# Software-pipelining the startup: input-block turns, splits and the lower-bound computation

A Trainium2 kernel in Tile, reviewed for correctness before it was run.

## The reference

~~~python
import math
import jax, jax.numpy as jnp
from jax import lax
import numpy as np
D_MODEL = 1024
BATCH = 1
SEQ = 1024
DEPTH = 2
N_A_LAYERS = DEPTH // 2
N_B_LAYERS = DEPTH - N_A_LAYERS
HG_HEADS = 8
HG_DIM = D_MODEL // HG_HEADS
HG_CHUNK = 32
SW_Q_HEADS = 16
SW_KV_HEADS = 4
SW_HEAD_DIM = D_MODEL // SW_Q_HEADS
SW_GROUP = SW_Q_HEADS // SW_KV_HEADS
SW_WINDOW = 128
REL_BUCKETS = 32
REL_MAX_DIST = 128
FFN_DIM = 2816
CONV_WIDTH = 3
ALPHA = (2.0 * DEPTH) ** 0.25
BETA = (8.0 * DEPTH) ** -0.25
LN_EPS = 1e-5
RMS_EPS = 1e-6
kernel_name = "yoco_hgrn2_swa_sink_convffn"
def layer_norm(x, g, b):
    xf = x.astype(jnp.float32)
    mu = xf.mean(-1, keepdims=True)
    var = jnp.square(xf - mu).mean(-1, keepdims=True)
    y = (xf - mu) * lax.rsqrt(var + LN_EPS) * g.astype(jnp.float32) + b.astype(jnp.float32)
    return y.astype(x.dtype)
def hgrn2_chunkwise(q, k, v, log_f):
    B, S, H, Dk = q.shape
    Dv = v.shape[-1]
    n = S // HG_CHUNK
    def chunks(a):
        return a.reshape(B, n, HG_CHUNK, H, a.shape[-1]).transpose(1, 0, 3, 2, 4)
    qc, kc, vc = chunks(q), chunks(k), chunks(v)
    bc = jnp.cumsum(chunks(log_f), axis=3)
    causal = jnp.tril(jnp.ones((HG_CHUNK, HG_CHUNK), dtype=bool))[:, :, None]
    def step(state, inp):
        q_, k_, v_, b_ = inp
        o_inter = jnp.einsum('bhtk,bhkv->bhtv', q_ * jnp.exp(b_), state)
        diff = b_[:, :, :, None, :] - b_[:, :, None, :, :]
        decay = jnp.where(causal, jnp.exp(jnp.minimum(diff, 0.0)), 0.0)
        scores = jnp.einsum('bhtsk,bhsk->bhts', q_[:, :, :, None, :] * decay, k_)
        o = o_inter + jnp.einsum('bhts,bhsv->bhtv', scores, v_)
        b_last = b_[:, :, -1, :]
        k_dec = k_ * jnp.exp(b_last[:, :, None, :] - b_)
        state = jnp.exp(b_last)[..., None] * state + jnp.einsum('bhsk,bhsv->bhkv', k_dec, v_)
        return state, o
    state0 = jnp.zeros((B, H, Dk, Dv), jnp.float32)
    _, o = lax.scan(step, state0, (qc, kc, vc, bc))
    return o.transpose(1, 0, 3, 2, 4).reshape(B, S, H, Dv)
def hgrn2_mixer(h, w_in, lower_bound, g_norm_w, w_out):
    B, S, D = h.shape
    q, f, i, g = jnp.split(h @ w_in, 4, axis=-1)
    def heads(a):
        return a.reshape(B, S, HG_HEADS, HG_DIM).astype(jnp.float32)
    lb = lower_bound.astype(jnp.float32).reshape(HG_HEADS, HG_DIM)
    fg = lb + (1.0 - lb) * jax.nn.sigmoid(heads(f))
    o = hgrn2_chunkwise(jax.nn.silu(heads(q)), 1.0 - fg, heads(i), jnp.log(fg))
    o = o * lax.rsqrt(jnp.mean(jnp.square(o), -1, keepdims=True) + RMS_EPS)
    o = o * g_norm_w.astype(jnp.float32) * jax.nn.silu(heads(g))
    return o.reshape(B, S, D).astype(h.dtype) @ w_out
def t5_causal_bucket(dist):
    exact = REL_BUCKETS // 2
    d = jnp.maximum(dist, 1).astype(jnp.float32)
    log_b = exact + (jnp.log(d / exact) / math.log(REL_MAX_DIST / exact)
                     * (REL_BUCKETS - exact)).astype(jnp.int32)
    return jnp.where(dist < exact, dist, jnp.minimum(log_b, REL_BUCKETS - 1))
def banded_bias_and_mask(rel_table, n_blocks):
    t = jnp.arange(SW_WINDOW)[:, None] + SW_WINDOW
    s = jnp.arange(2 * SW_WINDOW)[None, :]
    dist = t - s
    bias = rel_table[t5_causal_bucket(jnp.maximum(dist, 0))].transpose(2, 0, 1)
    band = (dist >= 0) & (dist < SW_WINDOW)
    has_prev = (jnp.arange(n_blocks) > 0)[:, None, None]
    mask = band[None] & (has_prev | (s >= SW_WINDOW)[None])
    return bias, mask
def swa_sink_mixer(h, k, v, w_q, sinks, bias, mask, w_out):
    B, S, D = h.shape
    nb = S // SW_WINDOW
    q = (h @ w_q).reshape(B, nb, SW_WINDOW, SW_KV_HEADS, SW_GROUP, SW_HEAD_DIM)
    def with_prev(a):
        ab = a.reshape(B, nb, SW_WINDOW, SW_KV_HEADS, SW_HEAD_DIM)
        prev = jnp.pad(ab, ((0, 0), (1, 0), (0, 0), (0, 0), (0, 0)))[:, :-1]
        return jnp.concatenate([prev, ab], axis=2)
    kk, vv = with_prev(k), with_prev(v)
    scale = SW_HEAD_DIM ** -0.5
    logits = jnp.einsum('bntgrd,bnsgd->bngrts', q, kk).astype(jnp.float32) * scale
    logits = logits + bias.astype(jnp.float32).reshape(SW_KV_HEADS, SW_GROUP, SW_WINDOW, 2 * SW_WINDOW)
    logits = jnp.where(mask[None, :, None, None], logits, -jnp.inf)
    sink = sinks.astype(jnp.float32).reshape(1, 1, SW_KV_HEADS, SW_GROUP, 1)
    m = jnp.maximum(logits.max(-1), sink)
    p = jnp.exp(logits - m[..., None])
    denom = p.sum(-1) + jnp.exp(sink - m)
    o = jnp.einsum('bngrts,bnsgd->bntgrd', p, vv.astype(jnp.float32))
    o = o / jnp.moveaxis(denom, -1, 2)[..., None]
    return o.reshape(B, S, D).astype(h.dtype) @ w_out
def conv_ffn(h, w_in, conv_w, conv_b, w_out):
    u = h @ w_in
    C = u.shape[-1]
    u = lax.conv_general_dilated(u, conv_w[:, None, :], window_strides=(1,),
                                 padding=[(CONV_WIDTH - 1, 0)],
                                 dimension_numbers=('NWC', 'WIO', 'NWC'),
                                 feature_group_count=C) + conv_b
    a, b = jnp.split(u, 2, axis=-1)
    return (jax.nn.silu(a) * b) @ w_out
def setup_inputs(seed: int = 0) -> dict:
    key = jax.random.key(seed)
    ks = jax.random.split(key, 24)
    D, F = D_MODEL, FFN_DIM
    kv_dim = SW_KV_HEADS * SW_HEAD_DIM
    nrm = jax.random.normal
    x = nrm(ks[0], (BATCH, SEQ, D), jnp.float32)
    hgrn_w_in = nrm(ks[1], (N_A_LAYERS, D, 4 * D), jnp.float32) * D ** -0.5
    hgrn_w_in = hgrn_w_in.at[..., 2 * D:3 * D].multiply(BETA)
    hgrn_lb_logits = nrm(ks[2], (N_A_LAYERS + 1, D), jnp.float32) * 0.5
    hgrn_gnorm_w = 1.0 + 0.02 * nrm(ks[3], (N_A_LAYERS, HG_DIM), jnp.float32)
    hgrn_w_out = nrm(ks[4], (N_A_LAYERS, D, D), jnp.float32) * D ** -0.5 * BETA
    swa_w_q = nrm(ks[5], (N_B_LAYERS, D, D), jnp.float32) * D ** -0.5
    swa_sinks = nrm(ks[6], (N_B_LAYERS, SW_Q_HEADS), jnp.float32) * 0.5
    swa_w_out = nrm(ks[7], (N_B_LAYERS, D, D), jnp.float32) * D ** -0.5 * BETA
    shared_w_kv = nrm(ks[8], (D, 2 * kv_dim), jnp.float32) * D ** -0.5
    shared_w_kv = shared_w_kv.at[:, kv_dim:].multiply(BETA)
    rel_bias = nrm(ks[9], (REL_BUCKETS, SW_Q_HEADS), jnp.float32) * 0.5
    ffn_w_in = nrm(ks[10], (DEPTH, D, 2 * F), jnp.float32) * D ** -0.5 * BETA
    ffn_conv_w = nrm(ks[11], (DEPTH, CONV_WIDTH, 2 * F), jnp.float32) * CONV_WIDTH ** -0.5
    ffn_conv_b = nrm(ks[12], (DEPTH, 2 * F), jnp.float32) * 0.02
    ffn_w_out = nrm(ks[13], (DEPTH, F, D), jnp.float32) * F ** -0.5 * BETA
    ln_mix_g = 1.0 + 0.02 * nrm(ks[14], (DEPTH, D), jnp.float32)
    ln_mix_b = 0.02 * nrm(ks[15], (DEPTH, D), jnp.float32)
    ln_ffn_g = 1.0 + 0.02 * nrm(ks[16], (DEPTH, D), jnp.float32)
    ln_ffn_b = 0.02 * nrm(ks[17], (DEPTH, D), jnp.float32)
    return {"x": x, "hgrn_w_in": hgrn_w_in, "hgrn_lb_logits": hgrn_lb_logits,
            "hgrn_gnorm_w": hgrn_gnorm_w, "hgrn_w_out": hgrn_w_out,
            "swa_w_q": swa_w_q, "swa_sinks": swa_sinks, "swa_w_out": swa_w_out,
            "shared_w_kv": shared_w_kv, "rel_bias": rel_bias,
            "ffn_w_in": ffn_w_in, "ffn_conv_w": ffn_conv_w, "ffn_conv_b": ffn_conv_b,
            "ffn_w_out": ffn_w_out, "ln_mix_g": ln_mix_g, "ln_mix_b": ln_mix_b,
            "ln_ffn_g": ln_ffn_g, "ln_ffn_b": ln_ffn_b}
def reference(x, hgrn_w_in, hgrn_lb_logits, hgrn_gnorm_w, hgrn_w_out,
              swa_w_q, swa_sinks, swa_w_out, shared_w_kv, rel_bias,
              ffn_w_in, ffn_conv_w, ffn_conv_b, ffn_w_out,
              ln_mix_g, ln_mix_b, ln_ffn_g, ln_ffn_b):
    B, S, D = x.shape
    n_blocks = S // SW_WINDOW
    lower_bounds = jnp.cumsum(jax.nn.softmax(hgrn_lb_logits.astype(jnp.float32), axis=0), axis=0)
    bias, mask = banded_bias_and_mask(rel_bias, n_blocks)
    h = x
    k_shared = v_shared = None
    for layer in range(DEPTH):
        if layer < N_A_LAYERS:
            mix = hgrn2_mixer(h, hgrn_w_in[layer], lower_bounds[layer],
                              hgrn_gnorm_w[layer], hgrn_w_out[layer])
        else:
            j = layer - N_A_LAYERS
            mix = swa_sink_mixer(h, k_shared, v_shared, swa_w_q[j], swa_sinks[j],
                                 bias, mask, swa_w_out[j])
        h = layer_norm(ALPHA * h + mix, ln_mix_g[layer], ln_mix_b[layer])
        ff = conv_ffn(h, ffn_w_in[layer], ffn_conv_w[layer], ffn_conv_b[layer], ffn_w_out[layer])
        h = layer_norm(ALPHA * h + ff, ln_ffn_g[layer], ln_ffn_b[layer])
        if layer == N_A_LAYERS - 1:
            k_flat, v_flat = jnp.split(h @ shared_w_kv, 2, axis=-1)
            k_shared = k_flat.reshape(B, S, SW_KV_HEADS, SW_HEAD_DIM)
            v_shared = v_flat.reshape(B, S, SW_KV_HEADS, SW_HEAD_DIM)
    return h
_drawn_inputs = setup_inputs
def setup_inputs(seed=0):
    import zlib
    import numpy as np
    out = dict(_drawn_inputs(seed))
    spreads = {}
    factors = {'hgrn_lb_logits': 4.483,
     'hgrn_gnorm_w': 25.717,
     'swa_sinks': 37.944,
     'rel_bias': 4.733,
     'ffn_conv_b': 8.0}
    for name, (base, spread) in spreads.items():
        noise = np.random.default_rng([zlib.crc32(name.encode()), seed]).standard_normal(out[name].shape)
        drawn = base * np.exp(spread * noise) if base else spread * noise
        out[name] = __import__('jax').numpy.asarray(drawn.astype(out[name].dtype))
    for name, factor in factors.items():
        out[name] = (out[name] * factor).astype(out[name].dtype)
    return out
~~~

## The kernel before

This version passed the check below.

Parts that the change does not touch are left out, as marked.

~~~python
from contextlib import ExitStack, nullcontext
import numpy as np
import concourse.bass as bass
import concourse.tile as tile
from concourse import mybir
from concourse._compat import with_exitstack
from concourse.masks import make_identity
F32 = mybir.dt.float32
F32R = mybir.dt.float32r
U8 = mybir.dt.uint8
AF = mybir.ActivationFunctionType
ALU = mybir.AluOpType
P = 128
S = 1024
D = 1024
NB = S // P
KC = D // P
BL = 32
NH = 8
FF = 2816
NF = FF // P
ALPHA = float(4.0 ** 0.25)
LN_EPS = 1e-5
RMS_EPS = 1e-6
FAR = 3.0e38
BUCKETS = (list(range(16)) + [16] * 3 + [17] * 2 + [18] * 3 + [19] * 3 + [20] * 4 + [21] * 4
# ... lines 27 to 45 left out
class Order:
# ... lines 47 to 53 left out
    def behind(self, us, least):
        return max(self.v - self.t + us, least)
    def spawn(self, gen, delay=0.0):
        task = [self.t + delay, gen]
        self.chains.append(task)
# ... lines 59 to 66 left out
    def later(self, delay, make):
        def one():
            make()
            yield 0.0
        return self.spawn(one(), delay)
    def tick(self):
        for task in sorted(self.chains, key=lambda k: k[0]):
            if task[0] <= self.t:
                self.step(task)
        while self.fill and self.v < self.t + 1.5 and self.fill():
            pass
    def finish(self, tasks):
        for task in tasks:
            while task[1] is not None:
                self.step(task)
@with_exitstack
def trunk(ctx: ExitStack, tc: tile.TileContext, a: dict, out: bass.AP):
    nc = tc.nc
    PS = bass.MemoryType.PSUM
    od = Order()
    EN = mybir.EngineType
    cp = ctx.enter_context(tc.tile_pool(name="cp", bufs=1))
    sm = ctx.enter_context(tc.tile_pool(name="sm", bufs=2))
    sp = ctx.enter_context(tc.tile_pool(name="sp", bufs=1))
    mmp = ctx.enter_context(tc.tile_pool(name="mmp", bufs=4, space=PS))
    axp = ctx.enter_context(tc.tile_pool(name="axp", bufs=2, space=PS))
    drp = ctx.enter_context(tc.tile_pool(name="drp", bufs=1, space=bass.MemoryType.DRAM))
    ident = cp.tile([P, P], F32, name="ident")
    nhalf = cp.tile([P, 1], F32, name="nhalf")
    par = cp.tile([P, 17], F32, name="par")
    cwt = cp.tile([P, 2, 4, 2 * NF], F32, name="cwt")
    lbt = cp.tile([P, 2, NH], F32, name="lbt")
    msk = cp.tile([P, 7 * BL + P], U8, name="msk")
    edge = cp.tile([P, 120], F32, name="edge")
    T = cp.tile([P, 2, KC, S], F32R, name="T")
    Y = cp.tile([P, 8, D], F32, name="Y")
    HL = cp.tile([P, 12, 1024], F32R, name="HL")
    rim = sp.tile([P, 32], F32, name="rim")
    h2d = drp.tile([P, 8, D], F32, name="h2d")
    ynd = drp.tile([P, 8, D], F32, name="ynd")
    gd = drp.tile([P, NF, S], F32, name="gd")
    rbd = drp.tile([16, 2 * P], F32, name="rbd")
    gd1 = drp.tile([2, D], F32, name="gd1")
    nc.gpsimd.dma_start(gd1, a["ln_mix_g"])
    bsd = [drp.tile([P, FF // 256, 2, D], F32, name=f"bsd{l}") for l in range(2)]
    def psmm():
        return mmp.tile([P, 512], F32, name="psmm")
    def psax():
        return axp.tile([P, 1024], F32, name="psax")
# ... lines 116 to 119 left out
    def raw_tail(pool):
        tail["raw"] = [pool.tile([P, 1024], F32, name=f"raw{i}") for i in range(3)]
# ... lines 122 to 177 left out
    def ln_half(tb, i):
        if tb not in half_stats:
            half_stats[tb] = sm.tile([P, 2, 6], F32, name="st", bufs=8)
        nc.vector.bn_stats(half_stats[tb][:, i, :], Y[:, tb, i * 512:(i + 1) * 512])
    def ln_stats(tb):
        st = half_stats.pop(tb)
        mv = sm.tile([P, 2], F32, name="mv")
        rs = sm.tile([P, 1], F32, name="rs")
        nc.vector.bn_aggr(mv, st)
        nc.vector.tensor_scalar(rs, mv[:, 1:2], 1.0, LN_EPS, op0=ALU.mult, op1=ALU.add)
        nc.gpsimd.tensor_tensor(rs, rs, nhalf, op=ALU.pow)
        return mv, rs
    def ln_affine(tb, rows, dst, n=1):
# ... lines 191 to 196 left out
        for hs in parts:
            nc.vector.scalar_tensor_tensor(y[:, hs], y[:, hs], rs, rows[1][:, hs], op0=ALU.mult, op1=ALU.add)
            nc.sync.dma_start(dst(hs), y[:, hs])
    def turn_block(tb):
        ps = psax()
        for kc in range(KC):
# ... lines 203 to 217 left out
    def ln_mid(tb):
        yield 11.0 if tb < 4 else 22.0
        turn_block(tb)
    def row_tiles(tiles, g, b):
        for r, v in zip(tiles, (g, b)):
# ... lines 223 to 244 left out
    def out_proj(us, begun, rows, resid, ff, ln):
# ... lines 246 to 250 left out
        for dh in range(2):
# ... lines 252 to 254 left out
            for tb in range(NB):
# ... lines 256 to 270 left out
                if dh == 1:
                    tasks.append(od.spawn(ln(tb)))
                    od.tick()
        return tasks
# ... lines 275 to 279 left out
    class Up:
        def __init__(self, l, pool, rx):
            self.l, self.rx = l, rx
            self.wv = a["ffn_w_in"][l].rearrange("(kc p) c -> p kc c", p=P)
            self.TX = pool.tile([P, 3, 2, 4, 512], F32R, name="TX")
# ... lines 285 to 353 left out
        def product(self, p, fc, ps):
            TX = self.TX
# ... lines 356 to 400 left out
        def run(self, ready, down):
            od.finish(ready[:4])
            tiles = [psax(), psax()]
            ax = [tiles[i % 2][:, i // 2 * 512:(i // 2 + 1) * 512] for i in range(4)]
            for (p, fc), ps in zip([(p, fc) for p in (4, 5) for fc in range(2)], ax):
                self.product(p, fc, ps)
            od.finish(ready[4:])
            mm = [psmm() for _ in range(4)]
            self.pairs = [mm, ax]
# ... lines 410 to 421 left out
            for fc in range(2, NF):
                if fc > 2:
                    self.weights(fc)
                for p in (1, 2, 6, 7, 4, 5, 3):
                    self.collect(p, fc, self.product(p, fc, banks[n % 8]))
                    n += 1
                    if fc == NF - 1 and p in (1, 6, 4):
                        down.ahead.append(down.operands(0, len(down.ahead)))
    class Down:
        H = NF // 2
        ORDER = [1, 2, 5, 6, 7, 3, 4]
        def __init__(self, l, raw):
            self.last = l == 1
            self.w, self.sums, self.tasks, self.ahead = a["ffn_w_out"][l], bsd[l], [], []
            self.raw = list(raw)
        def begin(self, pool, banks):
            self.banks = banks
            self.R = pool.tile([P, 2, self.H, 512], F32, name="R")
            n = len(self.ahead) % 3
            self.raw = self.raw[:3 - n] + [pool.tile([P, 1024], F32, name="rd")] + self.raw[3 - n:]
        def block_a(self, dst, k, ar, ac):
# ... lines 443 to 449 left out
        def operands(self, i, k):
            p = self.ORDER[i]
            R = self.R[:, :, k, :] if i > 1 else None
# ... lines 453 to 494 left out
        def evacuate(self, p, tb, ps, ln):
# ... lines 496 to 506 left out
            if p in (3, 4):
                task = ln(tb if p == 3 else tb + 4, self)
                if task is not None:
                    self.tasks.append(od.spawn(task))
        def product(self, i, ln):
            p, H = self.ORDER[i], self.H
            banks = self.banks[i % 2]
            hls, late = dict(enumerate(self.ahead)) if i == 0 else {}, H - (4 if p == 4 or self.last and p == 3 else 5)
            if self.last and p == 4:
                late = 0
            held = []
            steps = [(k, tb) for k in range(late) for tb in range(4)]
            for k, tb in steps + [(k, tb) for tb in range(4) for k in range(late, H)]:
                if k not in hls:
                    hls[k] = self.operands(i, k)
                hl = hls[k]
                mm3(banks[tb], lambda j: hl[:, j, 0, tb * P:(tb + 1) * P], lambda j: hl[:, j, 1, :],
                    k == 0, k == H - 1)
                od.tick()
                if k == H - 1:
                    if i < 2:
                        self.later.append(lambda p=p, tb=tb: self.evacuate(p, tb, banks[tb], ln))
                    elif p == 6 or self.last and p == 3:
                        held.append(tb)
                        if tb > 1:
                            self.evacuate(p, held.pop(0), banks[tb - 2], ln)
                    else:
                        self.evacuate(p, tb, banks[tb], ln)
                yield
            for tb in held:
                self.evacuate(p, tb, banks[tb], ln)
        def run(self, end_rows, ln):
            self.later = []
            residual = dict(zip(range(2, 40, 5), (0, 4, 1, 5, 2, 6, 3, 7)))
            for i in range(7):
                for n, _ in enumerate(self.product(i, ln)):
                    tb = residual.get(44 * i + n)
                    if tb is not None:
                        nc.sync.dma_start(Y[:, tb, :], ynd[:, tb, :])
                    if n % 4 == 3 and (i == 0 and n > 36 or i == 1 and n < 20 or i > 1) and self.later:
                        self.later.pop(0)()
                    if i == 5 and n == 20 and end_rows is not None:
                        row_tiles([self.free_rows(j) for j in range(2)], *end_rows)
            return self.tasks
        def free_rows(self, j):
            return self.R[:, 0, 2 * j:2 * j + 2, :].rearrange("p a n -> p (a n)")
    x = a["x"][0]
    w_in = a["hgrn_w_in"][0]
    w_iv = w_in.rearrange("(p kc) c -> p kc c", p=P)
    hgrn_pool = tc.tile_pool(name="hp", bufs=1, reuse_waits="tile")
    with tc.tile_pool(name="t", bufs=1, reuse_waits="tile") as raws, hgrn_pool as hp:
        raw_tail(raws)
        def ig_load(h, u):
            return load(lambda r: [(r.rearrange("p (k g c) -> p k g c", k=4, g=2)[:, :, g, :],
                                    w_iv[:, 4 * u:4 * u + 4, (2 + g) * D + h * P:(2 + g) * D + (h + 1) * P])
                                   for g in range(2)])
        def ig_split(raw, eng=None):
            return split_raw(raw, eng).rearrange("p h (k c) -> p h k c", k=4)
        def qf_load(h, g):
            c0 = g * D + h * P
            return load(lambda r: [(r.rearrange("p (k c) -> p k c", k=KC), w_iv[:, :, c0:c0 + P])])
        def qf_split(raw, eng=None):
            return split_raw(raw, eng).rearrange("p h (k c) -> p h k c", k=KC)
        VG = {-1: hp.tile([P, NB, 2, P], F32, name="VG", bufs=2)}
        values_in, soon, gated = [-1], [], {}
        def values(h, tb, ps):
            vg = VG[h][:, tb]
            nc.scalar.copy(vg, ps[:, 256:].rearrange("p (g c) -> p g c", g=2))
            yield 0.9
            nc.vector.tensor_tensor(vg, vg, ps[:, :256].rearrange("p (g c) -> p g c", g=2), op=ALU.add)
            od.vec(0.45)
            if tb == NB - 1:
                values_in[0] = h
            if tb % 2:
                G = VG[h][:, tb - 1:tb + 1, 1, :]
                sg = hp.tile([P, 2, P], F32, name="sg")
                yield 0.7
                nc.scalar.activation(sg, G, AF.Sigmoid)
                yield 0.8
                nc.vector.tensor_tensor(G, G, sg, op=ALU.mult)
                od.vec(0.4)
        def first_values(ps):
            pv = ps.rearrange("p (t g c) -> p t g c", t=2, g=2)
            vg = VG[0][:, :2]
            nc.scalar.activation(vg[:, :, 1, :], pv[:, :, 1, :], AF.Sigmoid)
            nc.scalar.copy(vg[:, :, 0, :], pv[:, :, 0, :])
            yield 1.4
            nc.vector.tensor_tensor(vg[:, :, 1, :], vg[:, :, 1, :], pv[:, :, 1, :], op=ALU.mult)
            od.vec(0.4)
        def ig_block(h, us, tp, ahead=None):
            if tp == 0:
                VG[h] = hp.tile([P, NB, 2, P], F32, name="VG", bufs=2)
            if ahead:
                ps = psmm()
                first_rows(us, ps, ahead)
                soon.append(od.spawn(first_values(ps)))
                gated[h] = soon[-1:]
            for tb in () if ahead else (2 * tp, 2 * tp + 1):
                ps, ts = psmm(), slice(tb * P, (tb + 1) * P)
                for kc in range(KC):
                    w = us[kc // 4]
                    nc.tensor.matmul(ps, T[:, 0, kc, ts], w[:, :, kc % 4, :], start=kc == 0, stop=False)
                    nc.tensor.matmul(ps[:, :256], T[:, 1, kc, ts], w[:, 0, kc % 4, :], start=False, stop=kc == KC - 1)
                    od.t += 0.347
                    od.tick()
                soon.append(od.spawn(values(h, tb, ps)))
                gated.setdefault(h, []).append(soon[-1])
                od.tick()
        def soon_all(left=0):
            while len(soon) > left:
                od.finish([soon.pop(0)])
        def ig_first(raw):
            hl = hl_at(ring["hl"] % 6)
            ring["hl"] += 1
            by_gate = lambda t: t.rearrange("p (k g c) -> p k g c", k=4, g=2)
            for g in range(2):
                nc.vector.tensor_copy(by_gate(hl[:, 0])[:, :, g, :], by_gate(raw)[:, :, g, :])
            low_part(hl[:, 1], raw, hl[:, 0], nc.gpsimd)
            return hl.rearrange("p h (k c) -> p h k c", k=4)
        def ig_second(raw):
            hl = hl_at(ring["hl"] % 6)
            ring["hl"] += 1
            for k in range(2):
                nc.scalar.copy(hl[:, 0, 512 * k:512 * (k + 1)], raw[:, 512 * k:512 * (k + 1)])
            low_part(hl[:, 1], raw, hl[:, 0], None)
            return hl.rearrange("p h (k c) -> p h k c", k=4)
        def first_rows(us, ps, ahead):
            for i in range(2):
                passes = [(0, 0, 0), (1, 0, 0), (0, 0, 1), (1, 0, 1), (0, 1, 0), (0, 1, 1)] if i == 0 else [
                    (0, 0, 0), (0, 0, 1), (0, 1, 0), (0, 1, 1), (1, 0, 0), (1, 0, 1)]
                for n, (x, w, u) in enumerate(passes):
                    for k in range(4):
                        nc.tensor.matmul(ps[:, i * 256:(i + 1) * 256], T[:, x, 4 * u + k, i * P:(i + 1) * P], us[u][:, w, k, :],
                                         start=n + k == 0, stop=n == 5 and k == 3)
                        od.t += 256 / 2365.0
                    if i == 0 and n == 3 or i == 1 and n in (1, 3):
                        next(ahead, None)
                    od.tick()
        still = Y[:, 7, :P]
        nc.vector.memset(still, 0.0)
        make_identity(nc, ident)
        nc.gpsimd.memset(nhalf, -0.5)
        one = hp.tile([P, P], F32, name="one")
        nc.gpsimd.memset(one, 1.0)
        A = hp.tile([P, NB, P], F32, name="A")
        nc.gpsimd.memset(A, 0.0)
        Ab = hp.tile([P, NB, BL], F32, name="Ab")
        nc.gpsimd.memset(Ab, 0.0)
        with tc.tile_pool(name="ep", bufs=1, reuse_waits="tile") as ep:
            pr = ep.tile([17, P], F32, name="pr")
            def x_load(tb):
                nc.sync.dma_start(Y[:, tb, :], x[tb * P:(tb + 1) * P, :])
            def x_quarters(tb, n):
                quarters(Y[:, tb:tb + n, :].rearrange("p n d -> p (n d)"), x[tb * P:(tb + n) * P, :])
            def x_turn(tb):
                turn_squares(Y[:, tb, :], Y[:, tb - 3, :])
            def x_split(tb):
                split_turned(tb, Y[:, tb - 3, :])
            def x_block(tb):
                ts = slice(tb * P, (tb + 1) * P)
                halves = [psmm() for _ in range(2)]
                for k in range(KC):
                    tr(halves[k // 4][:, k % 4 * P:(k % 4 + 1) * P], Y[:, tb, k::KC])
                for i, ps in enumerate(halves):
                    ks = slice(4 * i, 4 * i + 4)
                    split(T[:, 0, ks, ts], T[:, 1, ks, ts], ps.rearrange("p (k t) -> p k t", k=4))
            def x_pair(tb):
                for t in (tb, tb + 1):
                    yield 0.0
                    x_turn(t)
                    x_split(t)
                    yield 2.0
            warm = sm.tile([P, 1], F32, name="warm")
            mf = hp.tile([P, 7 * BL + P], F32, name="kd")
            nc.gpsimd.dma_start(pr[:16, :], a["hgrn_lb_logits"].rearrange("r (k p) -> (r k) p", p=P))
            nc.gpsimd.dma_start(pr[16:17, :], a["hgrn_gnorm_w"])
            with tc.manual_schedule(engines={EN.PE, EN.SP, EN.Activation, EN.DVE}):
                nc.scalar.activation(warm, nhalf, AF.Exp)
                x_load(0)
                raw0 = ig_load(0, 0)
                raw1 = ig_load(0, 1)
                for tb in range(1, 3):
                    x_load(tb)
                x_quarters(3, 1)
                us = [ig_first(raw0)]
                lm = ep.tile([P, NH], F32, name="lm")
                le = ep.tile([P, 2, NH], F32, name="le")
                idle = psmm()
                for n in (9, 3):
                    for _ in range(n):
                        nc.tensor.matmul(idle[:, :P], still, still, start=True, stop=True)
                    if n == 9:
                        x_block(0)
                us.append(ig_second(raw1))
                def x_first():
                    x_block(1)
                    yield 1.0
                    x_turn(3)
                    turn_block(2)
                    yield 1.2
                    x_split(3)
                def lower_bounds():
                    yield 0.0
                    ps = psmm()
                    nc.tensor.transpose(ps[:, :17], pr, ident[:17, :17])
                    nc.vector.tensor_copy(par, ps[:, :17])
                    nc.vector.tensor_tensor(lm, par[:, 0:8], par[:, 8:16], op=ALU.max)
                    for r in range(2):
                        nc.vector.tensor_tensor(le[:, r, :], par[:, 8 * r:8 * r + 8], lm, op=ALU.subtract)
                    nc.scalar.activation(le, le, AF.Exp)
                    nc.scalar.activation(warm, nhalf, AF.Sigmoid)
                    nc.vector.tensor_tensor(lm, le[:, 0, :], le[:, 1, :], op=ALU.add)
                    nc.vector.reciprocal(lm, lm)
                    nc.vector.tensor_tensor(lbt[:, 0, :], le[:, 0, :], lm, op=ALU.mult)
                    nc.vector.tensor_scalar(lbt[:, 1, :], lbt[:, 0, :], -1.0, 1.0, op0=ALU.mult, op1=ALU.add)
                bounds = od.spawn(lower_bounds(), 4.9)
                ahead = x_first()
                ig_block(0, us, 0, ahead=ahead)
                od.finish([od.spawn(ahead), bounds])
                x_quarters(4, 2)
                raws0 = {"f": qf_load(0, 1)}
                x_quarters(6, 2)
                raws0["q"] = qf_load(0, 0)
                nc.sync.dma_start(mf, a["masks"])
                w0 = {}
                for tp in range(1, NB // 2 - 1):
                    ahead = od.spawn(x_pair(2 * tp + 2), 0.5)
                    ig_block(0, us, tp)
                    od.finish([ahead])
                    soon_all(1)
                w0["f"] = qf_split(raws0["f"])
                ig_block(0, us, NB // 2 - 1)
                w0["q"] = qf_split(raws0["q"])
                soon_all()
                nc.vector.tensor_copy(msk, mf)
        def conv_params():
            yield 330.0
            for l in range(2):
                crs = []
                for k in range(2):
                    crs.append(hp.tile([88, P], F32, name="cr", bufs=2))
                    for j in range(2):
                        q = 2 * k + j
                        src = a["ffn_conv_w"][l, q] if q < 3 else a["ffn_conv_b"][l]
                        nc.scalar.dma_start(crs[k][44 * j:44 * (j + 1), :], src.rearrange("(c p) -> c p", p=P))
                yield 10.0
                for k, cr in enumerate(crs):
                    ps = psmm()
                    nc.tensor.transpose(ps[:, :88], cr, ident[:88, :88])
                    nc.vector.tensor_copy(cwt[:, l, 2 * k:2 * k + 2, :],
                                          ps[:, :88].rearrange("p (a b) -> p a b", a=2))
                    yield 3.0
            rb = hp.tile([32, 16], F32, name="rb")
            nc.scalar.dma_start(rb, a["rel_bias"])
            oh = hp.tile([32, 2 * P], F32, name="oh")
            nc.scalar.dma_start(oh, a["onehot"])
            yield 10.0
            ps = psmm()
            nc.tensor.matmul(ps[:16, :2 * P], rb, oh, start=True, stop=True)
            rl = hp.tile([16, 2 * P], F32, name="rl")
            nc.vector.tensor_scalar(rl, ps[:16, :2 * P], -1.0, None, op0=ALU.mult)
            yield 3.0
            nc.scalar.dma_start(rbd, rl)
        params = od.spawn(conv_params())
        def qf(h, weights):
            qs = hp.tile([P, S], F32, name="qs")
            fg = hp.tile([P, S], F32, name="fg")
            kp = hp.tile([P, S], F32, name="kp", bufs=2)
            for half in range(2):
                ts = slice(half * 512, (half + 1) * 512)
                ps = psmm()
                proj_T(weights["f"], half, ps)
                nc.scalar.activation(fg[:, ts], ps, AF.Sigmoid)
                nc.scalar.activation(fg[:, ts], fg[:, ts], AF.Identity, bias=lbt[:, 0, h:h + 1],
                                     scale=lbt[:, 1, h:h + 1])
                nc.scalar.activation(kp[:, ts], fg[:, ts], AF.Identity, bias=one[:, 0:1], scale=-1.0)
                yield
                ps = psmm()
                proj_T(weights["q"], half, ps)
                nc.scalar.activation(qs[:, ts], ps, AF.Sigmoid)
                def query(ts=ts, ps=ps):
                    nc.vector.tensor_tensor(qs[:, ts], qs[:, ts], ps, op=ALU.mult)
                    od.vec(0.7)
                if half == 0:
                    soon.append(od.later(1.2, query))
                else:
                    query()
                yield
            weights["out"] = qs, fg, kp
        def recur(h, qs, fg, kp):
            qp = hp.tile([P, S], F32, name="qp")
            tot = hp.tile([P, S], F32, name="tot")
            def column_sums(ps, r, n):
                rv = r.rearrange("p (c b t) -> p c b t", b=P // BL, t=n)
                for b in range(P // BL):
                    mm32(ps[b * BL:(b + 1) * BL], one[:, :BL], rv[:, :, b, :], cost=ps.shape[1] / 2400.0,
                         tile_position=(0, b * BL))
            def place(dst, mi, src, view=lambda t: t):
                mask = view(msk[:, mi * BL:(mi + 1) * BL])
                nc.vector.copy_predicated(dst, mask.unsqueeze(1).to_broadcast(list(dst.shape)), src)
                od.vec(0.4)
            def second(v, m):
                return v.rearrange("p c (b u m) -> p c b u m", u=2, m=m)[:, :, :, 1, :]
            def scores(i, pv, K, Q):
                m = 1 << i
                qv = Q.rearrange("p (c s) -> p c s", s=BL)
                pv = pv.rearrange("p c (b m) -> p c b m", m=m)
                for c in range(NB):
                    for b in range(P // BL):
                        o, g = b * BL, c * (P // BL) + b
                        mm32(pv[o:o + BL, c], K[:, g * BL:(g + 1) * BL], second(qv, m)[:, g], cost=0.03,
                             tile_position=(0, o))
                def put():
                    mask = msk[:, (2 + i) * BL:(3 + i) * BL].rearrange("p (b u m) -> p b u m", u=2, m=m)[:, :, 1, :]
                    dst = second(Ab, m)
                    nc.vector.copy_predicated(dst, mask.unsqueeze(1).to_broadcast(list(dst.shape)), pv)
                    od.vec(0.3)
                return put
            def blocks(i, pv, K, Q):
                m = 1 << i
                for c in range(NB):
                    for b in range(P // (2 * m)):
                        t = 2 * m * b + m
                        for o in range(2 * m * b, 2 * m * b + m, BL):
                            mm32(pv[o:o + BL, c, t:t + m], K[:, c * P + o:c * P + o + BL],
                                 Q[:, c * P + t:c * P + t + m], cost=0.03 * m / BL, tile_position=(0, o))
                def put():
                    for b in range(P // (2 * m)):
                        o = 2 * m * b
                        nc.scalar.copy(A[o:o + m, :, o + m:o + 2 * m], pv[o:o + m, :, o + m:o + 2 * m])
                return put
            def stash(i, t):
                halves = lambda v: v.rearrange("p (b u m) -> p b u m", u=2, m=1 << i)
                nc.scalar.copy(halves(t)[:, :, 1, :], halves(qp)[:, :, 1, :])
                nc.scalar.copy(halves(t)[:, :, 0, :], halves(kp)[:, :, 0, :])
                return t
            level = [fg, 0]
            def update(i):
                m = 1 << i
                nb = S // (2 * m)
                Tm, off = level
                qv = qp.rearrange("p (b u m) -> p b u m", u=2, m=m)
                kv = kp.rearrange("p (b u m) -> p b u m", u=2, m=m)
                tv = Tm[:, off:off + 2 * nb].rearrange("p (b u) -> p b u", u=2)
                nc.vector.tensor_tensor(qv[:, :, 1, :], qv[:, :, 1, :],
                                        tv[:, :, 0:1].to_broadcast([P, nb, m]), op=ALU.mult)
                nc.vector.tensor_tensor(kv[:, :, 0, :], kv[:, :, 0, :],
                                        tv[:, :, 1:2].to_broadcast([P, nb, m]), op=ALU.mult)
                noff = 0 if i == 0 else off + 2 * nb
                nc.vector.tensor_tensor(tot[:, noff:noff + nb], tv[:, :, 0], tv[:, :, 1], op=ALU.mult)
                level[:] = tot, noff
                od.vec(1.3 + nb / 700.0)
            yield 0.0
            r0 = hp.tile([P, S], F32, name="St")
            nc.vector.tensor_tensor(r0, qs, kp, op=ALU.mult)
            nc.vector.tensor_tensor(qp, qs, fg, op=ALU.mult)
            od.vec(4.4)
            idle = VG[h - 1].rearrange("p c g d -> p (c g d)")
            r1 = idle[:, S:S + S // 2]
            nc.vector.tensor_tensor(r1, kp[:, 0::2], qp[:, 1::2], op=ALU.mult)
            update(0)
            r2 = hp.tile([P, 2, S // 4, 2], F32, name="kd")
            for j in range(2):
                nc.vector.tensor_tensor(r2[:, j], kp[:, j::4].unsqueeze(2).to_broadcast([P, S // 4, 2]),
                                        qp.rearrange("p (b u) -> p b u", u=4)[:, :, 2:], op=ALU.mult)
            yield od.behind(-1.0, 5.0)
            update(1)
            early = stash(2, idle[:, :S])
            yield od.behind(0.0, 0.5)
            update(2)
            yield od.behind(0.6, 2.1)
            ps = psax()
            chunks = lambda t: t.rearrange("p (c t) -> p c t", c=NB)
            sums0, sums1, sums2 = ps[:, :256], ps[:, 256:384], ps[:, 512:768]
            column_sums(sums0, r0, 32)
            column_sums(sums1, r1, 16)
            column_sums(sums2, r2.rearrange("p j b u -> p (j b u)"), 16)
            puts = [scores(2, chunks(ps[:, 384:512]), early, early), scores(3, chunks(ps[:, 768:896]), kp, qp)]
            update(3)
            early = stash(4, hp.tile([P, S], F32, name="kd"))
# ... lines 887 to 900 left out
            early = stash(6, hp.tile([P, S], F32, name="kd"))
# ... lines 902 to 916 left out
            kd = hp.tile([P, S], F32, name="kd")
# ... lines 918 to 921 left out
            V, G = VG[h][:, :, 0, :], VG[h][:, :, 1, :]
# ... lines 923 to 926 left out
            St = hp.tile([P, NB, P], F32, name="St")
# ... lines 928 to 937 left out
            for c in range(NB):
                cs = slice(c * P, (c + 1) * P)
                mm32(ps[:, cs], A[:, c, :], V[:, c, :], stop=c == 0)
                if c:
                    mm32(ps[:, cs], qp[:, cs], St[:, c, :], start=False)
            od.finish(gated[h])
            og = hp.tile([P, NB, P], F32, name="og")
            pv = ps.rearrange("p (c t) -> p c t", c=NB)
            nc.vector.tensor_tensor(og, pv, G, op=ALU.mult)
            od.vec(1.2)
            values_done[0] = h
            normed.append(od.spawn(norm(h, pv, og)))
        def norm(h, pv, og):
            ss = sm.tile([P, NB], F32, name="ss")
            junk = hp.tile([P, P], F32, name="sq")
# ... lines 953 to 956 left out
            nc.gpsimd.tensor_scalar(ss, ss, 1.0 / P, RMS_EPS, op0=ALU.mult, op1=ALU.add)
            nc.gpsimd.tensor_tensor(ss, ss, nhalf.to_broadcast([P, NB]), op=ALU.pow)
            yield 5.4
            nc.vector.tensor_tensor(og, og, ss.unsqueeze(2).to_broadcast([P, NB, P]), op=ALU.mult)
# ... lines 961 to 1002 left out
        def rest():
            while lowparts:
                lay_low()
            od.finish(old)
            soon[:] = [t for t in soon if t[1] is not None]
            old[:] = soon
# ... lines 1009 to 1045 left out
        with tc.manual_schedule(engines={EN.PE, EN.SP, EN.Activation, EN.DVE, EN.Pool}):
# ... lines 1047 to 1058 left out
            def all_heads():
                h = -1
                while h < NH - 1:
# ... lines 1062 to 1064 left out
                    yield from recur(h, *args)
            task = od.spawn(all_heads())
            w = nw
            for h in range(1, NH):
# ... lines 1069 to 1086 left out
                for tp in range(NB // 2):
# ... lines 1088 to 1090 left out
                    if h == NH - 1 and tp:
                        moved.append(od.spawn(moves(tp - 1), 0.8))
                        if tp == 1:
                            rest()
# ... lines 1095 to 1104 left out
            soon_all()
            od.finish([params] + moved[:2])
            moved.append(od.spawn(moves(NB // 2 - 1), 3.0))
            us = out_us
            begun = []
# ... lines 1110 to 1125 left out
            while values_done[0] < NH - 1:
                od.step(task)
            od.finish(moved)
            while movelows:
                lay_moved()
            od.fill = None
            ps = psax()
            for tb in range(4, 6):
                begun.append(ps[:, (tb - 4) * 512:(tb - 3) * 512])
                out_part(begun[tb], us, tb, range(KC - 1))
            od.finish(normed)
    def ffn(l, begun, us, rows, resid, end_rows, ln):
        with tc.tile_pool(name=f"t{l}", bufs=1, reuse_waits="tile") as pool:
            tail["R"] = pool.tile([P, 3, 1024], F32R, name="HT")
            tail["raw"] = [pool.tile([P, 1024], F32, name=f"rx{i}") for i in range(3)]
            down = Down(l, tail["raw"])
            with tc.tile_pool(name=f"u{l}", bufs=1, reuse_waits="tile") as pu:
# ... lines 1143 to 1145 left out
            with tc.tile_pool(name=f"d{l}", bufs=1, reuse_waits="tile") as pd:
# ... lines 1147 to 1153 left out
    with (tc.tile_pool(name="ta", bufs=1, reuse_waits="tile") as raws,
          tc.tile_pool(name="at", bufs=1, reuse_waits="tile") as at):
        raw_tail(raws)
        Kh = at.tile([P, 2, 2, S], F32R, name="Kh")
        tri = at.tile([P, 2, P], F32, name="tri")
        nc.scalar.dma_start(tri, a["tri"])
        sinks = at.tile([P, P], F32, name="sk")
# ... lines 1161 to 1164 left out
        Kl = at.tile([P, 2, S], F32R, name="Kl")
        Vt = at.tile([P, NB, 256], F32, name="Vt")
# ... lines 1167 to 1192 left out
        W0 = at.tile([P, 2, 4, P], F32, name="W0")
        bfs = {}
        def bias_load(c):
            pp, r = divmod(c, 4)
            bfs[c] = at.tile([P, 2, P], F32, name="bf", bufs=3)
# ... lines 1198 to 1207 left out
        def q_proj(hl):
            qs, done = [], []
            yield qs, done
            for half in range(2):
                q = at.tile([P, 2, 512], F32R, name="q", bufs=3)
# ... lines 1213 to 1230 left out
        class Step:
# ... lines 1232 to 1246 left out
            def take(self):
                Xs = at.tile([P, 2, 2, P + 32], F32, name="X", bufs=4)
# ... lines 1249 to 1263 left out
            def exps(self):
                nm = sm.tile([P, 2, 2], F32, name="nm")
                self.dn = sm.tile([P, 2, 2], F32, name="dn")
                nc.vector.tensor_reduce(nm, self.Xs, axis=mybir.AxisListType.X, op=ALU.min)
                for e in range(2):
                    for jj in range(2):
                        nc.scalar.activation(self.Xs[:, e, jj, :], self.Xs[:, e, jj, :], AF.Exp, bias=nm[:, e, jj:jj + 1],
                                             scale=-1.0, accum_out=self.dn[:, e, jj:jj + 1])
            def shares(self):
# ... lines 1273 to 1316 left out
        with tc.manual_schedule(engines={EN.PE, EN.Activation, EN.DVE, EN.Pool}):
            od.finish(lns[:4])
            k_part(0)
            hl = q_unit(0)
# ... lines 1321 to 1325 left out
            for _ in range(4):
                next(g)
            od.finish(lns[4:6])
            v_part(2)
            while done:
                q_split(*done.pop(0))
            od.finish(lns[6:])
            k_part(1)
            hl = q_unit(1)
# ... lines 1335 to 1339 left out
            nc.scalar.activation(sm.tile([P, 1], F32, name="warm"), nhalf, AF.Exp)
# ... lines 1341 to 1420 left out
_INS = ["x", "hgrn_w_in", "hgrn_lb_logits", "hgrn_gnorm_w", "hgrn_w_out", "swa_w_q", "swa_sinks", "swa_w_out",
        "shared_w_kv", "rel_bias", "ffn_w_in", "ffn_conv_w", "ffn_conv_b", "ffn_w_out",
        "ln_mix_g", "ln_mix_b", "ln_ffn_g", "ln_ffn_b"]
def build(arrays):
    import concourse.bacc as bacc
    nc = bacc.Bacc("TRN2", target_bir_lowering=False, num_devices=1, dynamic_dma_scratch_size=1024)
    aps = {n: nc.dram_tensor(f"in_{n}_dram", v.shape, mybir.dt.from_np(v.dtype), kind="ExternalInput").ap()
           for n, v in arrays.items()}
    out = nc.dram_tensor("out_0_dram", (1, S, D), F32, kind="ExternalOutput").ap()
# ... lines 1430 to 1440 left out
~~~

## The change

The startup phase turns each 128-token block of x from block 3 on in 32x32 squares on the vector engine, then splits it into high and low parts in T. The change runs the turn of block t+1 right after the split of block t, so the vector engine is already past the next turn when that block's squares are needed. It also cuts the lower-bound computation into two parts and places them by hand inside `x_first`, instead of leaving them to a timed chain, so that the exponential and the sigmoid warm-up fall between vector steps.

~~~diff
--- before.py
+++ after.py
@@ -671,11 +671,11 @@
                     ks = slice(4 * i, 4 * i + 4)
                     split(T[:, 0, ks, ts], T[:, 1, ks, ts], ps.rearrange("p (k t) -> p k t", k=4))
             def x_pair(tb):
                 for t in (tb, tb + 1):
-                    yield 0.0
-                    x_turn(t)
                     x_split(t)
+                    if t < NB - 1:
+                        x_turn(t + 1)
                     yield 2.0
             warm = sm.tile([P, 1], F32, name="warm")
             mf = hp.tile([P, 7 * BL + P], F32, name="kd")
             nc.gpsimd.dma_start(pr[:16, :], a["hgrn_lb_logits"].rearrange("r (k p) -> (r k) p", p=P))
@@ -697,33 +697,35 @@
                         nc.tensor.matmul(idle[:, :P], still, still, start=True, stop=True)
                     if n == 9:
                         x_block(0)
                 us.append(ig_second(raw1))
-                def x_first():
-                    x_block(1)
-                    yield 1.0
-                    x_turn(3)
-                    turn_block(2)
-                    yield 1.2
-                    x_split(3)
-                def lower_bounds():
-                    yield 0.0
+                def lower_logits():
                     ps = psmm()
                     nc.tensor.transpose(ps[:, :17], pr, ident[:17, :17])
                     nc.vector.tensor_copy(par, ps[:, :17])
                     nc.vector.tensor_tensor(lm, par[:, 0:8], par[:, 8:16], op=ALU.max)
                     for r in range(2):
                         nc.vector.tensor_tensor(le[:, r, :], par[:, 8 * r:8 * r + 8], lm, op=ALU.subtract)
-                    nc.scalar.activation(le, le, AF.Exp)
-                    nc.scalar.activation(warm, nhalf, AF.Sigmoid)
+                def lower_bounds():
                     nc.vector.tensor_tensor(lm, le[:, 0, :], le[:, 1, :], op=ALU.add)
                     nc.vector.reciprocal(lm, lm)
                     nc.vector.tensor_tensor(lbt[:, 0, :], le[:, 0, :], lm, op=ALU.mult)
                     nc.vector.tensor_scalar(lbt[:, 1, :], lbt[:, 0, :], -1.0, 1.0, op0=ALU.mult, op1=ALU.add)
-                bounds = od.spawn(lower_bounds(), 4.9)
+                def x_first():
+                    x_block(1)
+                    x_turn(3)
+                    lower_logits()
+                    yield 1.0
+                    turn_block(2)
+                    nc.scalar.activation(le, le, AF.Exp)
+                    x_split(3)
+                    nc.scalar.activation(warm, nhalf, AF.Sigmoid)
+                    yield 1.2
+                    x_turn(4)
+                    lower_bounds()
                 ahead = x_first()
                 ig_block(0, us, 0, ahead=ahead)
-                od.finish([od.spawn(ahead), bounds])
+                od.finish([od.spawn(ahead)])
                 x_quarters(4, 2)
                 raws0 = {"f": qf_load(0, 1)}
                 x_quarters(6, 2)
                 raws0["q"] = qf_load(0, 0)
~~~

## The check

The check is the build for the chip, then a run in the instruction-level simulator with its race detector on. The run must end, and the outputs must be finite and agree with the reference within bounds. The ways it can end:

A. it passes
B. a data race: two accesses to the same memory (SBUF, PSUM or DRAM) that nothing orders, a PSUM bank conflict among them
C. a semaphore race: a wait that different increments can meet, or an increment or clear that is not ordered with a wait and can change what the wait sees
D. deadlock or hang: instructions wait on each other for ever, whether the build finds the cycle, the simulator stops, or the run times out
E. NaN or inf turns up in an output or on the way
F. wrong values: finite, but they differ from the reference by more than the check allows
G. a read of memory that was never written or still holds another tile's data, or an access out of bounds
H. the build refuses the kernel: no space, an operand or instruction that the hardware rules do not allow, or a check of the builder such as low-precision accumulation
I. the chip stops the program with an error

## The review, before the run

**Least trusted place: `x_turn(4)` against the load of block 4.**
- `x_first` has two yields, so three `next` calls exhaust it. `first_rows` makes exactly three: `i == 0 and n == 3`, then `i == 1 and n in (1, 3)`.
- The third call runs `x_turn(4)` and `lower_bounds()` while `ig_block(0, us, 0, ahead=ahead)` is still being traced. Even without that call, `od.finish([od.spawn(ahead)])` would run it.
- `x_turn(4)` is `turn_squares(Y[:, 4, :], Y[:, 1, :])`. By its pairing with `x_split`, which reads `Y[:, tb - 3, :]`, the source is `Y[:, 4, :]` and the destination is `Y[:, 1, :]`.

**Who has written `Y[:, 4, :]` by then?**
- `x_load(0)`, `x_load(1)` and `x_load(2)` fill blocks 0 to 2. `x_quarters(3, 1)` fills block 3.
- `nc.vector.memset(still, 0.0)` touches only `Y[:, 7, :P]`.
- Turn destinations so far: `x_turn(3)` writes block 0.
- The only load of block 4 is `x_quarters(4, 2)`, which stands after `od.finish([od.spawn(ahead)])` and was not moved.

Dependencies follow the order of the code. The DVE turn therefore has no producer for its source, and the later DMA is held behind it as a write after read. The engines DVE and SP are also under `tc.manual_schedule`, which keeps code order only within each engine; it is the write after read that keeps the load from being lifted ahead of the turn.

Before the change, `x_turn(4)` was first traced from `x_pair(4)`, spawned in the `tp` loop after both `x_quarters` calls. Now `x_pair(4)` begins with `x_split(4)` and never repeats the turn. Block 4 is therefore not repaired when its data arrives.

`Y` sits in the `bufs=1` pool `cp`, opened first, so those bytes are fresh SBUF, which the simulator holds as NaN. The turn moves 128x1024 such values into `Y[:, 1, :]`. `x_split(4)` would carry them into T for tokens 512 to 639, and the head projections would follow.

**Other turns and splits, found safe.**
- `x_pair(4)` does split 4, turn 5, split 5, turn 6. `x_pair(6)` does split 6, turn 7, split 7. The guard `t < NB - 1` stops turn 8.
- Sources 5, 6 and 7 are loaded by `x_quarters(4, 2)` and `x_quarters(6, 2)`, both traced before the loop.
- Turn 4 overwrites block 1 after `x_block(1)` read it. Turn 5 overwrites block 2 after `turn_block(2)`. Turns 6 and 7 overwrite blocks 3 and 4 after turns 3 and 4 read them. Tracked dependencies order these.
- The idle matmuls read `still` before `x_quarters(6, 2)` reloads block 7.

**Lower bounds, found safe.**
- `lower_logits` writes `lm` and `le`, the Exp on `le` comes in the next segment, and `lower_bounds` comes in the third. RAW order holds in the trace.
- `pr` is loaded by the gpsimd DMAs before the scheduled block.
- `lbt` is complete before `qf` uses it.

**PSUM, found safe.** `mmp` has four slots. In order they go to `idle`, the two halves of `x_block(0)`, and the long-lived `ps` of `ig_block`. Then `x_block(1)` takes the slots of `idle` and the first half, and `lower_logits` takes that of the second half. Each earlier use is drained by then, so there is no slot cycle.

**Deadlock and races.** The later DMA waits on the DVE turn, and the turn waits on PE reads of block 1. None of them waits on that DMA. The accesses are ordered, only in the wrong order, so a race report is unlikely.

**Failure kind.** The primary event is a read of never-written memory. Because such memory is modelled as NaN, the same fault could instead be reported as a non-finite value on the way. No code closes this suspicion: the body of `turn_squares` is not shown, but any turn of block 4 must read block 4.

Chances: A 3%, B 2%, C 1%, D 2%, E 37%, F 2%, G 51%, H 1%, I 1%.

Forecast: G

## The result

The version read memory that it had not written, or went out of bounds.

~~~text
RuntimeError: Attempt to read data for sbuf tensor Y_82 (id: 13) accessed memory that's uninitialized
~~~

## The repair

A later version passed the same check. Against the failing version:

~~~diff
--- before.py
+++ after.py
@@ -682,18 +682,19 @@
             nc.gpsimd.dma_start(pr[16:17, :], a["hgrn_gnorm_w"])
             with tc.manual_schedule(engines={EN.PE, EN.SP, EN.Activation, EN.DVE}):
                 nc.scalar.activation(warm, nhalf, AF.Exp)
                 x_load(0)
                 raw0 = ig_load(0, 0)
                 raw1 = ig_load(0, 1)
                 for tb in range(1, 3):
                     x_load(tb)
                 x_quarters(3, 1)
+                x_quarters(4, 2)
                 us = [ig_first(raw0)]
                 lm = ep.tile([P, NH], F32, name="lm")
                 le = ep.tile([P, 2, NH], F32, name="le")
                 idle = psmm()
                 for n in (9, 3):
                     for _ in range(n):
                         nc.tensor.matmul(idle[:, :P], still, still, start=True, stop=True)
                     if n == 9:
                         x_block(0)
@@ -719,19 +720,18 @@
                     nc.scalar.activation(le, le, AF.Exp)
                     x_split(3)
                     nc.scalar.activation(warm, nhalf, AF.Sigmoid)
                     yield 1.2
                     x_turn(4)
                     lower_bounds()
                 ahead = x_first()
                 ig_block(0, us, 0, ahead=ahead)
                 od.finish([od.spawn(ahead)])
-                x_quarters(4, 2)
                 raws0 = {"f": qf_load(0, 1)}
                 x_quarters(6, 2)
                 raws0["q"] = qf_load(0, 0)
                 nc.sync.dma_start(mf, a["masks"])
                 w0 = {}
                 for tp in range(1, NB // 2 - 1):
                     ahead = od.spawn(x_pair(2 * tp + 2), 0.5)
                     ig_block(0, us, tp)
                     od.finish([ahead])
~~~

## Which parts matter

Each of these was run through the same check:

- only the part of the repair at lines 691 to 691 (from `us = [ig_first(raw0)]`) of the failing version: passed the check
- only the part of the repair at lines 728 to 728 (from `x_quarters(4, 2)`) of the failing version: read memory that it had not written, or went out of bounds, as before

## Why

The fault is a read placed ahead of the startup's only printed load of its data. In the failing version the last segment of `x_first` runs `x_turn(4)`, which calls `turn_squares(Y[:, tb, :], Y[:, tb - 3, :])` with `tb` equal to 4. Its source is `Y[:, 4, :]`. Its destination must be `Y[:, 1, :]`, because `x_split` reads `Y[:, tb - 3, :]`.

**Code order.**
- `x_load(0)`, `x_load(1)`, `x_load(2)` and `x_quarters(3, 1)` fill blocks 0 to 3 of `Y`.
- `ig_block(0, us, 0, ahead=ahead)` calls `first_rows`, which advances `ahead` three times: once under `i == 0 and n == 3`, and twice under `i == 1 and n in (1, 3)`.
- `x_first` has two yields, so it has three segments. The third advance runs `x_turn(4)` and `lower_bounds()` inside `first_rows`.
- `od.finish([od.spawn(ahead)])` follows and finds the generator exhausted.
- Only then comes `x_quarters(4, 2)`, the one load printed in the startup that fills blocks 4 and 5.

The printed writes to `Y` before the third advance are those four loads, the memset of `Y[:, 7, :P]`, and the destination of `x_turn(3)`, which is block 0. None touches block 4. The dependency tracker follows code order, so it gives the turn no producer and makes the later load wait for the turn. The order is enforced, but it is the wrong one. The simulator meets the read first and stops with `Attempt to read data for sbuf tensor Y_82`, which matches the tile named `Y`.

The earlier version was safe because block 4 was first turned in `x_pair(4)`, spawned at `tp` equal to 1. That loop stands after all three `x_quarters` calls. The change moved the turn ahead by one block and left the load where it was.

**The repair.** It has two parts, and the runs of the parts decide between them.
- Adding `x_quarters(4, 2)` after `x_quarters(3, 1)` passes on its own. It puts the load ahead of every segment of `x_first`, so the turn has a producer to wait for. This is a real cure, since the turn now reads the intended rows of `x`.
- Removing the later `x_quarters(4, 2)` on its own fails as before, since block 4 is then not loaded before the turn at all.

With only the addition the two blocks are loaded twice with the same rows. The second load is traced before `x_pair(4)`. No turn has written blocks 4 or 5 as scratch by then, because `x_turn(3)` and `x_turn(4)` write blocks 0 and 1, block 4 first becomes a turn's destination at `x_turn(7)`, and no turn writes block 5. The removal therefore saves a redundant transfer and has no part in the cure. The early load is safe for the same reason.

The split of the lower-bound code into `lower_logits` and `lower_bounds` is not involved. Neither part of the repair touches it, and the passing version keeps it.

**Not settled.** The message names the tensor but no instruction or column. That the reader is the turn of block 4 follows from code order and from the repair. The body of `turn_squares` is not printed, so which of its instructions read first is open.

## On a chip

It would also do harm on a chip: the turn would take whatever bytes block 4 of `Y` held and the split would carry them into `T`, giving wrong values for tokens 512 to 639 and for whatever later tokens the recurrence reaches. Nothing would repair this, since `x_pair(4)` in the failing version begins with `x_split(4)` and never turns the block again. This rests on the code's order alone; no chip run is shown.

## The review in hindsight

The review was right in cause and letter. The deciding step was comparing the place of `x_turn(4)` with that of its load: "The only load of block 4 is `x_quarters(4, 2)`". Counting the `next` calls in `first_rows` against the two yields of `x_first` placed the turn inside `ig_block(0, us, 0, ahead=ahead)`, and the review noted that `od.finish([od.spawn(ahead)])`, which also precedes the load, would run it otherwise. It then checked that `x_pair(4)` does not repeat the turn, so nothing rescues the block later.

One step was looser than the run. The review wrote that the turn "moves 128x1024 such values into `Y[:, 1, :]`" as NaN and held 37% for a non-finite value. The simulator refused the read itself, so no such values were moved.

## What to carry to other kernels

When a consumer is pulled earlier for pipelining, find the load of exactly the block it now reads and compare the two positions in code order. Automatic dependencies give an early reader no producer and make the late load wait behind it, so the code order itself must be right. With generators, count the yields against every `next` call to learn where each segment is really traced. Before moving a load earlier, check that no scratch write to that block falls between the new place and its reader.
